# Step schedule of the mLSTM mixer: placing the two decay preparations of the second head pair's first head within the `(1, "v")` weight group

A Trainium2 kernel in raw Bass, reviewed for correctness before it was run.

## The reference

~~~python
import jax, jax.numpy as jnp
from jax import lax
import numpy as np
D_MODEL = 1024
BATCH = 1
SEQ = 512
DEPTH = 1
MIX_WIDTH = D_MODEL
CONV_WIDTH = MIX_WIDTH // 2
CONV_GROUPS = 8
CONV_K = 3
MLSTM_HEADS = 4
MLSTM_V_DIM = (MIX_WIDTH - CONV_WIDTH) // MLSTM_HEADS
MLSTM_QK_DIM = MLSTM_V_DIM // 2
CHUNK = 128
D_FF = 2816
FFN_RESIDUAL_SCALE = 0.5
EPS = 1e-6
NEG_INF = -1e30
IN_SIZES = (CONV_WIDTH, CONV_WIDTH, CONV_WIDTH,
            MLSTM_HEADS * MLSTM_QK_DIM, MLSTM_HEADS * MLSTM_QK_DIM,
            MLSTM_HEADS * MLSTM_V_DIM, MLSTM_HEADS * MLSTM_V_DIM,
            2 * MLSTM_HEADS, 2 * MLSTM_HEADS)
W_IN_COLS = sum(IN_SIZES)
def rmsnorm(x, g):
    x32 = x.astype(jnp.float32)
    y = x32 * lax.rsqrt(jnp.mean(x32 * x32, axis=-1, keepdims=True) + EPS)
    return (y * g.astype(jnp.float32)).astype(x.dtype)
def swiglu(x, w_in, w_out):
    gate, up = jnp.split(x @ w_in, 2, axis=-1)
    return (jax.nn.silu(gate) * up) @ w_out
def mlstm_chunkwise(q, k, v, li, lf):
    B, H, S, DK = q.shape
    DV = v.shape[-1]
    NC = S // CHUNK
    q = q.reshape(B, H, NC, CHUNK, DK)
    k = k.reshape(B, H, NC, CHUNK, DK)
    v = v.reshape(B, H, NC, CHUNK, DV)
    li = li.reshape(B, H, NC, CHUNK)
    lf = lf.reshape(B, H, NC, CHUNK)
    b = jnp.cumsum(lf, axis=-1)
    g = b[..., -1]
    causal = jnp.tril(jnp.ones((CHUNK, CHUNK), dtype=bool))
    D = jnp.where(causal, b[..., :, None] - b[..., None, :] + li[..., None, :], NEG_INF)
    m_intra = jnp.max(D, axis=-1)
    w = g[..., None] - b + li
    m_chunk = jnp.max(w, axis=-1)
    e = jnp.exp(w - m_chunk[..., None])
    C_chunk = jnp.einsum('bhcl,bhclk,bhclv->bhckv', e, k, v)
    n_chunk = jnp.einsum('bhcl,bhclk->bhck', e, k)
    def step(carry, inp):
        C, n, m = carry
        g_c, Cc, nc, mc = inp
        m_new = jnp.maximum(g_c + m, mc)
        a = jnp.exp(g_c + m - m_new)
        s = jnp.exp(mc - m_new)
        C_new = a[..., None, None] * C + s[..., None, None] * Cc
        n_new = a[..., None] * n + s[..., None] * nc
        return (C_new, n_new, m_new), (C, n, m)
    init = (jnp.zeros((B, H, DK, DV), jnp.float32),
            jnp.zeros((B, H, DK), jnp.float32),
            jnp.full((B, H), NEG_INF, jnp.float32))
    xs = (jnp.moveaxis(g, 2, 0), jnp.moveaxis(C_chunk, 2, 0),
          jnp.moveaxis(n_chunk, 2, 0), jnp.moveaxis(m_chunk, 2, 0))
    _, (C_prev, n_prev, m_prev) = lax.scan(step, init, xs)
    C_prev = jnp.moveaxis(C_prev, 0, 2)
    n_prev = jnp.moveaxis(n_prev, 0, 2)
    m_prev = jnp.moveaxis(m_prev, 0, 2)
    m_inter = b + m_prev[..., None]
    m_t = jnp.maximum(m_inter, m_intra)
    P = jnp.exp(D - m_t[..., None]) * jnp.einsum('bhctk,bhcsk->bhcts', q, k)
    inter = jnp.exp(m_inter - m_t)
    numer = inter[..., None] * jnp.einsum('bhctk,bhckv->bhctv', q, C_prev) \
        + jnp.einsum('bhcts,bhcsv->bhctv', P, v)
    denom = inter * jnp.einsum('bhctk,bhck->bhct', q, n_prev) + jnp.sum(P, axis=-1)
    h = numer / jnp.maximum(jnp.abs(denom), jnp.exp(-m_t))[..., None]
    return h.reshape(B, H, S, DV)
def mixer(xn, w_in, conv_w, conv_b, gate_i_bias, gate_f_bias, head_gain, w_out):
    Bsz, S, _ = xn.shape
    H, DK, DV = MLSTM_HEADS, MLSTM_QK_DIM, MLSTM_V_DIM
    split_points = [int(p) for p in np.cumsum(IN_SIZES)[:-1]]
    bg, cg, hc, q, k, v, o, ig, fg = jnp.split(xn @ w_in, split_points, axis=-1)
    u = cg * hc
    u = lax.conv_general_dilated(u, conv_w[:, None, :].astype(u.dtype), window_strides=(1,),
                                 padding=[(1, 1)], dimension_numbers=('NWC', 'WIO', 'NWC'),
                                 feature_group_count=CONV_WIDTH)
    y_conv = bg * (u + conv_b.astype(u.dtype))
    def heads(t, d):
        return t.reshape(Bsz, S, H, d).transpose(0, 2, 1, 3).astype(jnp.float32)
    qh = heads(q, DK) * (DK ** -0.5)
    kh = heads(k, DK)
    vh = heads(v, DV)
    li = (ig.astype(jnp.float32) + gate_i_bias.astype(jnp.float32)).reshape(Bsz, S, 2, H).transpose(2, 0, 3, 1)
    lf = jax.nn.log_sigmoid(fg.astype(jnp.float32) + gate_f_bias.astype(jnp.float32)).reshape(Bsz, S, 2, H).transpose(2, 0, 3, 1)
    h_fwd = mlstm_chunkwise(qh, kh, vh, li[0], lf[0])
    flip = lambda t: jnp.flip(t, axis=2)
    h_bwd = flip(mlstm_chunkwise(flip(qh), flip(kh), flip(vh), flip(li[1]), flip(lf[1])))
    h = h_fwd + h_bwd
    h = h * lax.rsqrt(jnp.mean(h * h, axis=-1, keepdims=True) + EPS) \
        * head_gain.astype(jnp.float32).reshape(H, 1, DV)
    h = h.transpose(0, 2, 1, 3).reshape(Bsz, S, H * DV).astype(xn.dtype)
    y_mlstm = jax.nn.sigmoid(o) * h
    return jnp.concatenate([y_conv, y_mlstm], axis=-1) @ w_out
def first_inputs(seed: int = 0) -> dict:
    key = jax.random.key(seed)
    ks = jax.random.split(key, 20)
    H = MLSTM_HEADS
    def nrm(k, shape, scale):
        return jax.random.normal(k, shape, jnp.float32) * scale
    def gain(k, n):
        return 1.0 + 0.05 * jax.random.normal(k, (DEPTH, n), jnp.float32)
    f_bias = jnp.tile(jnp.linspace(3.0, 6.0, H, dtype=jnp.float32), 2)[None, :] + nrm(ks[12], (DEPTH, 2 * H), 0.1)
    return {
        'x': jax.random.normal(ks[0], (BATCH, SEQ, D_MODEL), jnp.float32),
        'norm_ffn1_pre': gain(ks[1], D_MODEL),
        'norm_ffn1_post': gain(ks[2], D_MODEL),
        'w_ffn1_in': nrm(ks[3], (DEPTH, D_MODEL, 2 * D_FF), D_MODEL ** -0.5),
        'w_ffn1_out': nrm(ks[4], (DEPTH, D_FF, D_MODEL), D_FF ** -0.5),
        'norm_mix_pre': gain(ks[5], D_MODEL),
        'norm_mix_post': gain(ks[6], D_MODEL),
        'w_mix_in': nrm(ks[7], (DEPTH, D_MODEL, W_IN_COLS), D_MODEL ** -0.5),
        'conv_w': nrm(ks[8], (DEPTH, CONV_K, CONV_WIDTH), CONV_K ** -0.5),
        'conv_b': nrm(ks[9], (DEPTH, CONV_WIDTH), 0.02),
        'gate_i_bias': nrm(ks[10], (DEPTH, 2 * H), 0.1),
        'gate_f_bias': f_bias,
        'mlstm_norm': gain(ks[11], H * MLSTM_V_DIM),
        'w_mix_out': nrm(ks[13], (DEPTH, MIX_WIDTH, D_MODEL), MIX_WIDTH ** -0.5),
        'norm_ffn2_pre': gain(ks[14], D_MODEL),
        'norm_ffn2_post': gain(ks[15], D_MODEL),
        'w_ffn2_in': nrm(ks[16], (DEPTH, D_MODEL, 2 * D_FF), D_MODEL ** -0.5),
        'w_ffn2_out': nrm(ks[17], (DEPTH, D_FF, D_MODEL), D_FF ** -0.5),
    }
def first_block(x, norm_ffn1_pre, norm_ffn1_post, w_ffn1_in, w_ffn1_out,
              norm_mix_pre, norm_mix_post, w_mix_in, conv_w, conv_b,
              gate_i_bias, gate_f_bias, mlstm_norm, w_mix_out,
              norm_ffn2_pre, norm_ffn2_post, w_ffn2_in, w_ffn2_out):
    for l in range(DEPTH):
        h = swiglu(rmsnorm(x, norm_ffn1_pre[l]), w_ffn1_in[l], w_ffn1_out[l])
        x = x + FFN_RESIDUAL_SCALE * rmsnorm(h, norm_ffn1_post[l])
        h = mixer(rmsnorm(x, norm_mix_pre[l]), w_mix_in[l], conv_w[l], conv_b[l],
                  gate_i_bias[l], gate_f_bias[l], mlstm_norm[l], w_mix_out[l])
        x = x + rmsnorm(h, norm_mix_post[l])
        h = swiglu(rmsnorm(x, norm_ffn2_pre[l]), w_ffn2_in[l], w_ffn2_out[l])
        x = x + FFN_RESIDUAL_SCALE * rmsnorm(h, norm_ffn2_post[l])
    return x
N_HEADS = 16
HEAD_DIM = D_MODEL // N_HEADS
D_ATTN = N_HEADS * HEAD_DIM
BLOCK_Q = 128
SB_SCALE = HEAD_DIM ** -0.5
POOL_WINDOWS = (2, 4, 8, 16)
N_POOL_GROUPS = len(POOL_WINDOWS)
D_POOL = D_MODEL
POOL_GROUP_DIM = D_POOL // N_POOL_GROUPS
SPLITS = (D_ATTN, D_ATTN, D_ATTN, D_ATTN, D_POOL, D_POOL, D_MODEL, D_MODEL)
IN_COLS = sum(SPLITS)
def rms_norm(x, gain):
    xf = x.astype(jnp.float32)
    y = xf * lax.rsqrt(jnp.mean(xf * xf, axis=-1, keepdims=True) + EPS)
    return (y * gain.astype(jnp.float32)).astype(x.dtype)
def stick_breaking_attention(q, k, v):
    S = q.shape[2]
    outs = []
    for i in range(S // BLOCK_Q):
        q0, q1 = i * BLOCK_Q, (i + 1) * BLOCK_Q
        qb = q[:, :, q0:q1]
        kb = k[:, :, :q1]
        vb = v[:, :, :q1]
        z = jnp.einsum('bhqd,bhkd->bhqk', qb, kb).astype(jnp.float32) * SB_SCALE
        q_pos = jnp.arange(q0, q1)[:, None]
        k_pos = jnp.arange(q1)[None, :]
        mask = k_pos < q_pos
        log_1m_beta = jnp.where(mask, -jax.nn.softplus(z), 0.0)
        suffix = lax.cumsum(log_1m_beta, axis=3, reverse=True) - log_1m_beta
        w = jnp.where(mask, jnp.exp(jax.nn.log_sigmoid(z) + suffix), 0.0)
        outs.append(jnp.einsum('bhqk,bhkd->bhqd', w.astype(vb.dtype), vb))
    return jnp.concatenate(outs, axis=2)
def multiscale_causal_pool(u, pool_w, pool_scale):
    B, S, _ = u.shape
    uf = u.astype(jnp.float32)
    pos_count = jnp.arange(S) + 1
    diffs = []
    for g, win in enumerate(POOL_WINDOWS):
        ug = uf[:, :, g * POOL_GROUP_DIM:(g + 1) * POOL_GROUP_DIM]
        cs = jnp.cumsum(ug, axis=1)
        cs_shift = jnp.pad(cs, ((0, 0), (win, 0), (0, 0)))[:, :S]
        count = jnp.minimum(pos_count, win).astype(jnp.float32)[None, :, None]
        diffs.append((cs - cs_shift) / count - ug)
    d = jnp.stack(diffs, axis=2).astype(u.dtype)
    mixed = jnp.einsum('bsgc,gcd->bsgd', d, pool_w).reshape(B, S, D_POOL)
    return mixed * pool_scale
def hybrid_layer(x, c, norm_gain, w_ada, b_ada, w_in, pool_w, pool_scale,
                 w_branch_a, w_branch_b, w_out):
    B, S, D = x.shape
    mod = jax.nn.silu(c) @ w_ada + b_ada
    shift, scale, gate = jnp.split(mod, 3, axis=-1)
    h = rms_norm(x, norm_gain) * (1.0 + scale[:, None, :]) + shift[:, None, :]
    proj = h @ w_in
    offs = np.cumsum(SPLITS)[:-1].tolist()
    q, k, v, z_a, u, z_b, m_a, m_b = jnp.split(proj, offs, axis=-1)
    to_heads = lambda t: t.reshape(B, S, N_HEADS, HEAD_DIM).transpose(0, 2, 1, 3)
    attn = stick_breaking_attention(to_heads(q), to_heads(k), to_heads(v))
    attn = attn.transpose(0, 2, 1, 3).reshape(B, S, D_ATTN)
    p_a = (attn * jax.nn.silu(z_a)) @ w_branch_a
    pooled = multiscale_causal_pool(u, pool_w, pool_scale)
    p_b = (pooled * jax.nn.silu(z_b)) @ w_branch_b
    merged = jax.nn.sigmoid(m_a) * p_a + jax.nn.sigmoid(m_b) * p_b
    out = merged @ w_out
    return x + gate[:, None, :] * out
def second_inputs(seed: int = 0) -> dict:
    key = jax.random.key(seed)
    ks = jax.random.split(key, 13)
    f32 = jnp.float32
    nrm = lambda k, shape, s: jax.random.normal(k, shape, f32) * s
    return {
        "x": nrm(ks[0], (BATCH, SEQ, D_MODEL), 1.0),
        "c": nrm(ks[1], (BATCH, D_MODEL), 1.0),
        "norm_gain": 1.0 + nrm(ks[2], (DEPTH, D_MODEL), 0.05),
        "w_ada": nrm(ks[3], (DEPTH, D_MODEL, 3 * D_MODEL), 0.5 * D_MODEL ** -0.5),
        "b_ada": nrm(ks[4], (DEPTH, 3 * D_MODEL), 0.01),
        "w_in": nrm(ks[5], (DEPTH, D_MODEL, IN_COLS), D_MODEL ** -0.5),
        "pool_w": nrm(ks[6], (DEPTH, N_POOL_GROUPS, POOL_GROUP_DIM, POOL_GROUP_DIM), POOL_GROUP_DIM ** -0.5),
        "pool_scale": 1.0 + nrm(ks[7], (DEPTH, D_POOL), 0.1),
        "w_branch_a": nrm(ks[8], (DEPTH, D_ATTN, D_MODEL), D_ATTN ** -0.5),
        "w_branch_b": nrm(ks[9], (DEPTH, D_POOL, D_MODEL), D_POOL ** -0.5),
        "w_out": nrm(ks[10], (DEPTH, D_MODEL, D_MODEL), D_MODEL ** -0.5),
        "final_gain": 1.0 + nrm(ks[11], (D_MODEL,), 0.05),
    }
def second_block(x, c, norm_gain, w_ada, b_ada, w_in, pool_w, pool_scale,
              w_branch_a, w_branch_b, w_out, final_gain):
    for l in range(DEPTH):
        x = hybrid_layer(x, c, norm_gain[l], w_ada[l], b_ada[l], w_in[l], pool_w[l],
                         pool_scale[l], w_branch_a[l], w_branch_b[l], w_out[l])
    return rms_norm(x, final_gain)
def setup_inputs(seed=0):
    out = dict(first_inputs(seed))
    for name, value in second_inputs(seed + 1).items():
        if name != "x":
            out[name + "_2"] = value
    return out
def reference(
    x, norm_ffn1_pre, norm_ffn1_post, w_ffn1_in, w_ffn1_out, norm_mix_pre, norm_mix_post,
    w_mix_in, conv_w, conv_b, gate_i_bias, gate_f_bias, mlstm_norm, w_mix_out, norm_ffn2_pre,
    norm_ffn2_post, w_ffn2_in, w_ffn2_out, c_2, norm_gain_2, w_ada_2, b_ada_2, w_in_2, pool_w_2,
    pool_scale_2, w_branch_a_2, w_branch_b_2, w_out_2, final_gain_2,
):
    x = first_block(
        x, norm_ffn1_pre, norm_ffn1_post, w_ffn1_in, w_ffn1_out, norm_mix_pre, norm_mix_post,
        w_mix_in, conv_w, conv_b, gate_i_bias, gate_f_bias, mlstm_norm, w_mix_out,
        norm_ffn2_pre, norm_ffn2_post, w_ffn2_in, w_ffn2_out,
    )
    return second_block(
        x, c_2, norm_gain_2, w_ada_2, b_ada_2, w_in_2, pool_w_2, pool_scale_2, w_branch_a_2,
        w_branch_b_2, w_out_2, final_gain_2,
    )
_drawn_inputs = setup_inputs
def setup_inputs(seed=0):
    import zlib
    import numpy as np
    out = dict(_drawn_inputs(seed))
    spreads = {}
    factors = {'conv_b': 4.475,
     'gate_i_bias': 8.0,
     'mlstm_norm': 3.189,
     'norm_ffn2_post': 3.614,
     'norm_gain_2': 8.0,
     'b_ada_2': 8.0,
     'pool_scale_2': 8.0}
    for name, (base, spread) in spreads.items():
        noise = np.random.default_rng([zlib.crc32(name.encode()), seed]).standard_normal(out[name].shape)
        drawn = base * np.exp(spread * noise) if base else spread * noise
        out[name] = __import__('jax').numpy.asarray(drawn.astype(out[name].dtype))
    for name, factor in factors.items():
        out[name] = (out[name] * factor).astype(out[name].dtype)
    return out
~~~

## The kernel before

This version passed the check below.

Parts that the change does not touch are left out, as marked.

~~~python
import concourse.bass as bass
from concourse import mybir
from contextlib import ExitStack
fp32 = mybir.dt.float32
f32r = mybir.dt.float32r
bf16 = mybir.dt.bfloat16
ALU = mybir.AluOpType
ACT = mybir.ActivationFunctionType
AX = mybir.AxisListType
P = 128
T = 512
TB = T // P
D = 1024
KD = D // P
FF = 2816
KF = FF // P
SLOT = 2048
CB = SLOT // KD
EPS = 1e-6
NEG = -1e30
ORDER = [7, 6, 5, 4, 0, 1, 2, 3]
PAIR = [6, 4, 0, 2]
COLS = slice(0, T // 2), slice(T // 2, T)
HEADS = 4
DK = 64
DV = 128
CONV = 512
QO, KO, VO, OO, GO = 3 * CONV, 3 * CONV + 256, 3 * CONV + 512, 3 * CONV + 1024, 3 * CONV + 1536
PAIRS = 8
WINDOWS = (2, 4, 8, 16)
ZSCALE = 0.125
NFI = 2 * FF // CB
NFO = KF // 2
S_F1I = 0
S_F1O = S_F1I + NFI
S_MIX = S_F1O + NFO
S_MO = S_MIX + 12
S_F2I = S_MO + 4
S_F2O = S_F2I + NFI
S_ATT = S_F2O + NFO
S_POOL = S_ATT + 2 * PAIRS
S_FIN = S_POOL + 9
S_OUT = S_FIN + 16
S_END = S_OUT + 4
POOL_ORDER = [("u", 0), ("u", 1), ("z", 0), ("u", 2), ("z", 1), ("u", 3), ("z", 2), ("z", 3)]
MIXER = [(0, "qk", {6: [("spread",)], 7: [("rows", 0)]}),
         (0, "v", {}),
         (0, "cg", {0: [("rows", 2)], 4: [("S", 0, 0, 0), ("S", 0, 0, 1)], 5: [("S", 0, 0, 2), ("S", 0, 0, 3), ("cols",)], 6: [("prep", 0, 0, 0)],
                    7: [("vt", 0, 0), ("vt", 0, 1), ("prep", 0, 0, 1), ("weigh", 0, 0, 0)]}),
         (0, "o", {0: [("weigh", 0, 0, 1)], 2: [("mm", 0, 0, 0), ("div", 0, 0, 0)], 3: [("S", 0, 1, 0)],
                   4: [("mm", 0, 0, 1), ("S", 0, 1, 1), ("div", 0, 0, 1)], 5: [("S", 0, 1, 2), ("prep", 0, 1, 0)], 6: [("S", 0, 1, 3)],
                   7: [("prep", 0, 1, 1), ("weigh", 0, 1, 0)]}),
         (1, "qk", {0: [("weigh", 0, 1, 1)], 2: [("mm", 0, 1, 0), ("div", 0, 1, 0)], 4: [("mm", 0, 1, 1), ("div", 0, 1, 1)],
                    5: [("hn", 0, 0)], 6: [("hn", 0, 1)]}),
         (1, "v", {0: [("hx", 0, 0), ("hx", 0, 1)], 2: [("prep", 1, 0, 0)], 5: [("prep", 1, 0, 1)], 6: [("S", 1, 0, 0), ("S", 1, 0, 1)],
                   7: [("S", 1, 0, 2), ("hy", 0, 0)]}),
         (0, "hc", {0: [("S", 1, 0, 3), ("hy", 0, 1), ("weigh", 1, 0, 0), ("weigh", 1, 0, 1)], 1: [("hz", 0, 0), ("hz", 0, 1)], 3: [("vt", 1, 0), ("vt", 1, 1)],
                    4: [("mm", 1, 0, 0), ("S", 1, 1, 0), ("div", 1, 0, 0)], 5: [("S", 1, 1, 1)], 6: [("mm", 1, 0, 1), ("S", 1, 1, 2), ("div", 1, 0, 1)],
                    7: [("S", 1, 1, 3), ("prep", 1, 1, 0)]}),
         (0, "bg", {0: [("prep", 1, 1, 1), ("weigh", 1, 1, 0)], 1: [("weigh", 1, 1, 1)], 4: [("mm", 1, 1, 0), ("div", 1, 1, 0)],
                    5: [("conv", 0)], 6: [("mm", 1, 1, 1), ("div", 1, 1, 1), ("hn", 1, 0)], 7: [("hn", 1, 1)]}),
         (1, "o", {2: [("hx", 1, 0), ("hx", 1, 1)], 6: [("hy", 1, 0)], 7: [("hy", 1, 1)]}),
         (1, "cg", {0: [("hz", 1, 0)], 1: [("hz", 1, 1)], 2: [("split", 0)], 4: [("split", 1)]}),
         (1, "hc", {}),
         (1, "bg", {0: [("conv", 1)]})]
V_STEPS = {1: [("sums",)], 2: [("spread",), ("ada", 0)], 3: [("ada", 1), ("ada", 2)], 4: [("ada", 3)], 5: [("ada", 4)], 6: [("ada", 5)]}
WORK = {}
for _, _, during in MIXER:
    for k in sorted(during):
        for step in during[k]:
            if step[0] in ("S", "cols", "vt", "hy"):
                WORK[step] = len(WORK) + 1
MIX_OUT = (0, 2, 3, 1)
MIX_READ = {entry[:2]: n + 1 for n, entry in enumerate(MIXER)}
ATT_PE = {0: [("Q", 0, 0), ("Q", 0, 1), ("PV", 1), ("V",)], 1: [("Q", 0, 2)], 2: [("Q", 0, 3)], 4: [("T", 0, 0), ("Q", 1, 0)],
          5: [("T", 0, 1)], 7: [("Q", 1, 1), ("T", 0, 2), ("Q", 1, 2)], 8: [("T", 0, 3)], 9: [("Q", 1, 3)],
          10: [("PV", 0), ("T", 1, 0)], 12: [("T", 1, 1)], 13: [("T", 1, 2)], 15: [("T", 1, 3)]}
ATT_ACT = {0: [("v2",), ("Q", 0, 0), ("sum", 1), ("Q", 0, 1), ("hi", 0, 0), ("V",)], 1: [("Q", 0, 2)], 2: [("Q", 0, 3), ("gah",)],
           4: [("T", 0, 0), ("hi", 0, 1), ("Q", 1, 0)], 5: [("T", 0, 1)], 7: [("T", 0, 2), ("sz",), ("Q", 1, 1)],
           8: [("T", 0, 3), ("Q", 1, 2)], 9: [("Q", 1, 3), ("k own",), ("hi", 1, 0)], 10: [("T", 1, 0), ("hi", 1, 1)],
           12: [("T", 1, 1), ("q own",), ("sum", 0)], 13: [("T", 1, 2), ("k other",)], 15: [("T", 1, 3)]}
ATT_DVE = {0: [("Q", 0, 0), ("sum", 1), ("gate",), ("Q", 0, 1), ("lo", 0, 0), ("V",)], 1: [("Q", 0, 2)],
           4: [("T", 0, 0), ("Q", 0, 3)], 5: [("T", 0, 1), ("lo", 0, 1), ("Q", 1, 0)], 7: [("T", 0, 2), ("zs",), ("Q", 1, 1)],
           8: [("T", 0, 3), ("Q", 1, 2)], 9: [("Q", 1, 3), ("gal",)], 10: [("T", 1, 0), ("lo", 1, 0)],
           12: [("T", 1, 1), ("k low",), ("sum", 0)], 13: [("T", 1, 2), ("q low",)], 15: [("T", 1, 3), ("lo", 1, 1)]}
ATT_LATE = ("PV", 1), ("sum", 1), ("gate",), ("gah",), ("gal",)
class Chain:
    def __init__(self, engine, sem):
        self.engine, self.sem, self.base, self.n, self.i, self.per = engine, sem, 0, 0, None, 0
    def enter(self, i, per, start=0):
        self.base, self.n, self.i, self.per = self.base + self.n - start * per, 0, i, per
    def leave(self, end):
        assert self.n == self.per, self.n
        self.base, self.n, self.i = self.base + end * self.per, 0, None
    def link(self, instruction):
        self.n += 1
        at = self.base + self.n
        if self.i is not None:
            at = self.i * self.per + at
        instruction.then_inc(self.sem, 1)
        self.engine.wait_ge(self.sem, at)
def program(nc, a, out):
    with ExitStack() as ctx:
        keep = ctx
        def sb(name, shape, dt=fp32, where=None):
            return (where or keep).enter_context(nc.sbuf_tensor(name, shape, dt))
        def sem(name):
            return ctx.enter_context(nc.semaphore(name))
        xT = sb("xT", [P, KD, T])
        ah = sb("ah", [P, KD, T], f32r)
        al = sb("al", [P, KD, T], f32r)
        raw = [sb(f"raw{i}", [P, SLOT]) for i in range(2)]
        wh = [sb(f"wh{i}", [P, SLOT], f32r) for i in range(2)]
        wl = [sb(f"wl{i}", [P, SLOT], f32r) for i in range(2)]
        sq = sb("sq", [P, 2, T])
        rstd = sb("rstd", [P, T])
        r4 = sb("r4", [P, TB])
        acc = sb("acc", [P, T])
        scrap = sb("scrap", [P, 4])
        tt = sb("tt", [P, 2, T])
        ident = sb("ident", [P, P])
        ones = sb("ones", [P, P])
        maskF = sb("maskF", [P, P])
        maskB = sb("maskB", [P, P])
        identb = sb("identb", [P, P], bf16)
        maskS = sb("maskS", [P, P], bf16)
        zero1 = sb("zero1", [P, 1])
        par_rows = sb("par_rows", [P, P])
        par = sb("par", [P, P])
        gbias = sb("gbias", [P, 1])
        gw = sb("gw", [P, KD, 16])
        sc = sb("sc", [P, KD])
        mod = sb("mod", [P, 24])
        gmod = sb("gmod", [P, KD])
        cT = sb("cT", [P, 2, TB, 64])
        d4 = sb("d4", [P, 2, TB // 2])
        h4 = sb("h4", [P, HEADS, TB])
        invc = sb("invc", [P, 4, 16])
        h7 = sb("h7", [P, T])
        room = sb("room", [P, 32])
        with ExitStack() as phase:
            hid = sb("hid", [P, KF, T], where=phase)
            sg = sb("sg", [P, 2, T], where=phase)
            gt = sb("gt", [P, 2, T], where=phase)
            rh = sb("rh", [P, 2, 2, T], f32r, where=phase)
            rl = sb("rl", [P, 2, 2, T], f32r, where=phase)
            ada_raw = sb("ada_raw", [P, KD, P], where=phase)
            ada = sb("ada", [P, 3 * D], where=phase)
        with ExitStack() as phase:
            xtok = sb("xtok", [P, TB, D], where=phase)
        with ExitStack() as phase:
            outS = sb("outS", [P, TB, D], where=phase)
        with ExitStack() as phase:
            with ExitStack() as inner:
                gh = sb("gh", [P, KD, P], f32r, where=inner)
                gl = sb("gl", [P, KD, P], f32r, where=inner)
            with ExitStack() as inner:
                yh = sb("yh", [P, 2, 2, T], f32r, where=inner)
                yl = sb("yl", [P, 2, 2, T], f32r, where=inner)
            E = sb("E", [P, 2, TB, T], where=phase)
            Sx = sb("Sx", [P, TB, T], where=phase)
            Mb = sb("Mb", [P, 4, T], where=phase)
            mrow = sb("mrow", [64, T], where=phase)
            erow = sb("erow", [64, T], where=phase)
            vT = sb("vT", [P, 2, T], where=phase)
            vS = sb("vS", [P, 2, TB, P + 1], where=phase)
            ux = sb("ux", [P, 2, T + 2], where=phase)
            gap = sb("gap", [P, 48], where=phase)
            qS = sb("qS", [P, T], where=phase)
            kS = sb("kS", [P, T], where=phase)
            cgS = sb("cgS", [P, 2, T], where=phase)
            with ExitStack() as inner:
                ql = sb("ql", [P, 2, T], f32r, where=inner)
            ct = sb("ct", [P, 2, T], where=phase)
            sgo = sb("sgo", [P, HEADS, T], where=phase)
            hs = sb("hs", [P, 2, T], where=phase)
            yA = sb("yA", [P, 4, T], where=phase)
            with ExitStack() as inner:
                k2m = sb("k2m", [P, 2, T], f32r, where=inner)
                q2m = sb("q2m", [P, 2, T], f32r, where=inner)
            yB = sb("yB", [P, 4, T], where=phase)
        dt_, dg = h7, acc[:].rearrange("p (b t) -> p b t", t=P)
        y_unit = yA[:, 0:2, :], yB[:, 0:2, :], yA[:, 2:4, :], yB[:, 2:4, :]
        rsq = sq[:, 0, :]
        zrow, lrow = E[:, 0, 0, :], E[:, 0, 1, :]
        frow, brow, crow = E[0:64, 0, 2, :], E[0:64, 0, 3, :], E[0:64, 1, 0, :]
        with ExitStack() as phase:
            gah = sb("gah", [P, KD, T], f32r, where=phase)
            gal = sb("gal", [P, KD, T], f32r, where=phase)
            with ExitStack() as inner:
                wTh = sb("wTh", [P, TB, T], f32r, where=inner)
                wTl = sb("wTl", [P, TB, T], f32r, where=inner)
                Gc = sb("Gc", [P, P * TB * (TB + 1) // 2 + 64], where=inner)
                Wt = sb("Wt", [P, P * TB * (TB + 1) // 2], where=inner)
                vph = sb("vph", [P, 2, TB, P], f32r, where=inner)
                vp = sb("vp", [P, 2, TB, P], f32r, where=inner)
                zs = sb("zs", [P, T], where=inner)
                ga = sb("ga", [P, T], where=inner)
                be = sb("be", [P, 2, T], where=inner)
                g1 = sb("g1", [P, 2, T], where=inner)
                q2 = sb("q2", [P, 2, T], f32r, where=inner)
                k2 = sb("k2", [P, 2, T], f32r, where=inner)
                kl = sb("kl", [P, 2, T], f32r, where=inner)
            dh = sb("dh", [P, KD, T], f32r, where=phase)
            dl = sb("dl", [P, KD, T], f32r, where=phase)
            with ExitStack() as inner:
                zb = sb("zb", [P, KD, T], where=inner)
                uS = sb("uS", [P, 2, T], where=inner)
                p1 = sb("p1", [P, 2, T], where=inner)
            mg = sb("mg", [P, KD, T], where=phase)
            sm = sb("sm", [P, 2, T], where=phase)
            sn = sb("sn", [P, 2, T], where=phase)
        sb2, m1, p2, m2, sz = tt, tt, sq, sq, h7
        pvl, v2 = acc, rstd
        ps = ctx.enter_context(nc.psum_tensor("ps", [P, 8, T], fp32))
        raw_full = [sem(f"raw_full{i}") for i in range(2)]
        hi_done, lo_done, hi_front = sem("hi_done"), sem("lo_done"), sem("hi_front")
        raw_first, hi_first, lo_first = sem("raw_first"), sem("hi_first"), sem("lo_first")
        slot_used = sem("slot_used")
        x_in, par_in = [sem(f"x_in{b}") for b in range(TB)], sem("par_in")
        gates_in = sem("gates_in")
        const_done, par_cols, par_ready = sem("const_done"), sem("par_cols"), sem("par_ready")
        xt_mm = sem("xt_mm")
        x_ready = sem("x_ready")
        x_act = sem("x_act")
        x_odd = sem("x_odd")
        sq_done, acc_step, sum_done = sem("sq_done"), sem("acc_step"), sem("sum_done")
        var_done, rstd_done, rb_done = sem("var_done"), sem("rstd_done"), sem("rb_done")
        bank_done = sem("bank_done")
        gt_done, ut_done = sem("gt_done"), sem("ut_done")
        t_done, ah_done, a_ready = sem("t_done"), sem("ah_done"), sem("a_ready")
        silu_done, hid_ready = sem("silu_done"), sem("hid_ready")
        rhi_done, rlo_done = sem("rhi_done"), sem("rlo_done")
        h7_done = sem("h7_done")
        ev_done, rs_done = sem("ev_done"), sem("rs_done")
        sc_done, ada_in, ada_step, ada_mm, mod_done = sem("sc_done"), sem("ada_in"), sem("ada_step"), sem("ada_mm"), sem("mod_done")
        act_self, dve_self, pool_self = sem("act_self"), sem("dve_self"), sem("pool_self")
        gpad, gw_hi, gw_lo, gate_mm = sem("gpad"), sem("gw_hi"), sem("gw_lo"), sem("gate_mm")
        edges = sem("edges")
        z_done, abs_done, ln_done, rows_done, erow_done = sem("z_done"), sem("abs_done"), sem("ln_done"), sem("rows_done"), sem("erow_done")
        mrow_done = sem("mrow_done")
        wk_mm, wk_free = sem("wk_mm"), sem("wk_free")
        pf_done, so_done = sem("pf_done"), sem("so_done")
        zr_done, qk_hi, qk_lo = sem("zr_done"), sem("qk_hi"), sem("qk_lo")
        row_out = sem("row_out")
        row_in = [sem(f"row_in{u}") for u in range(4)]
        dg_done, E_done, p_ready = sem("dg_done"), sem("E_done"), sem("p_ready")
        u_mm, h_done, hr_done, hsr_done, hn_done = sem("u_mm"), sem("h_done"), sem("hr_done"), sem("hsr_done"), sem("hn_done")
        y_done = sem("y_done")
        att_init = sem("att_init")
        vp_done = sem("vp_done")
        pv_low, pv_sum = sem("pv_low"), sem("pv_sum")
        q_mm, sig_done, w_done, t_mm, thi_done, tlo_done = sem("q_mm"), sem("sig_done"), sem("w_done"), sem("t_mm"), sem("thi_done"), sem("tlo_done")
        v_mm, vhi_done, vlo_done, pv_mm, ga_done, gah_done, gal_done = sem("v_mm"), sem("vhi_done"), sem("vlo_done"), sem("pv_mm"), sem("ga_done"), sem("gah_done"), sem("gal_done")
        qe_done, ke_done, ve_done, sz_done, zs_done = sem("qe_done"), sem("ke_done"), sem("ve_done"), sem("sz_done"), sem("zs_done")
# ... lines 256 to 282 left out
        WMI, WMO = wview("w_mix_in"), wview("w_mix_out")
        WHI, WHO = wview("w_in_2"), wview("w_out_2")
        WBA, WBB = wview("w_branch_a_2"), wview("w_branch_b_2")
        WAD = wview("w_ada_2")
        PWV = a["pool_w_2"].rearrange("o g (k p) c -> p (o g k) c", p=P)
        evacuated = {slot: (pf_done, n) for slot, n in MIX_READ.items()}
        R_F1, R_MO, R_F2, R_OUT = 0, NFO, NFO + 4, 2 * NFO + 4
        HALVED = {1: 0, 3: 1}
        BANKS = {0: 0, 1: 15, 2: 30, 3: 37}
# ... lines 292 to 295 left out
        X_DVE = 5
        FIRST, OTHER = slice(SLOT // 2, SLOT), slice(0, SLOT // 2)
        XB = {0: 0, 1: X_DVE, 2: X_DVE + 2, 3: X_DVE + 4, 4: X_DVE + 8}
        XO = {1: 0, 2: 6, 3: 12}
        ACC = {0: 0, 1: 6, 2: 10, 3: 12, 4: 16, 5: 22, 6: 28, 7: 31}
        NORM = {0: 0, 1: 1, 2: 3, 3: 4, 4: 6, 5: 7, 6: 8, 7: 9}
        READY = {0: 0, 1: 8, 2: 24, 3: 40}
        T_OF = {1: 0, 3: 1, 5: 2, 6: 3, 7: 4}
        OUT_ORDER = ORDER[1:] + ORDER[:1]
        OUT_ACT, OUT_DVE = [4, 1, 7], [3, 5, 6, 0, 2]
# ... lines 306 to 311 left out
        HALF = slice(0, DK), slice(DK, 2 * DK)
# ... lines 313 to 328 left out
        spare = nc.dram_tensor("spare", (64, T), fp32, kind="Internal").ap()
# ... lines 330 to 498 left out
        def _(act):
# ... lines 500 to 662 left out
            def mixer_step(kind, *step):
# ... lines 664 to 680 left out
                elif kind == "vt":
                    act.wait_ge(u_mm, 4 * step[0])
                    from_work((kind, *step), vS[:, step[1], :, 0:P], lambda s: s.rearrange("p (b d) -> p b d", d=P))
                elif kind == "prep":
                    p, h, d = step
                    u, row = 4 * p + 2 * h + d, 32 * d + 2 * p + h
# ... lines 687 to 912 left out
        def _(dve):
# ... lines 914 to 1120 left out
            def mixer_step(kind, *step):
# ... lines 1122 to 1135 left out
                elif kind == "rows" and step[0] == 1:
# ... lines 1137 to 1148 left out
                    nc.vector.tensor_scalar(erow[:], erow[:], 88.0, None, ALU.min).then_inc(rows_done, 1)
                elif kind == "prep":
                    p, h, d = step
                    u = 4 * p + 2 * h + d
# ... lines 1153 to 1183 left out
                elif kind == "hn":
# ... lines 1185 to 1189 left out
                    nc.vector.reciprocal(mean, mean).then_inc(hr_done, 1)
                elif kind == "hx":
                    p, h = step
                    head = 2 * p + h
# ... lines 1194 to 1892 left out
def kernel(**inputs):
# ... lines 1894 to 1899 left out
    for name, value in inputs.items():
        value = np.ascontiguousarray(value)
        arrays["in_" + name] = value
        aps[name] = nc.dram_tensor("in_" + name, value.shape, m.dt.from_np(value.dtype), kind="ExternalInput").ap()
    out = nc.dram_tensor("out_0", (1, T, D), m.dt.float32, kind="ExternalOutput").ap()
# ... lines 1905 to 1907 left out
~~~

## The change

The `MIXER` table says which mLSTM step each engine runs beside each block of the mixer's input projection. The change retimes the two `prep` steps of pair 1, head 0 inside the `(1, "v")` group. The forward preparation runs one block earlier, and the backward one moves to the last block, next to the score steps and shortly before the `weigh` steps that use both. The aim is to even out the work between evacuations without changing the arithmetic.

~~~diff
--- before.py
+++ after.py
@@ -51,9 +51,9 @@
                    4: [("mm", 0, 0, 1), ("S", 0, 1, 1), ("div", 0, 0, 1)], 5: [("S", 0, 1, 2), ("prep", 0, 1, 0)], 6: [("S", 0, 1, 3)],
                    7: [("prep", 0, 1, 1), ("weigh", 0, 1, 0)]}),
          (1, "qk", {0: [("weigh", 0, 1, 1)], 2: [("mm", 0, 1, 0), ("div", 0, 1, 0)], 4: [("mm", 0, 1, 1), ("div", 0, 1, 1)],
                     5: [("hn", 0, 0)], 6: [("hn", 0, 1)]}),
-         (1, "v", {0: [("hx", 0, 0), ("hx", 0, 1)], 2: [("prep", 1, 0, 0)], 5: [("prep", 1, 0, 1)], 6: [("S", 1, 0, 0), ("S", 1, 0, 1)],
+         (1, "v", {0: [("hx", 0, 0), ("hx", 0, 1)], 1: [("prep", 1, 0, 0)], 7: [("prep", 1, 0, 1)], 6: [("S", 1, 0, 0), ("S", 1, 0, 1)],
                    7: [("S", 1, 0, 2), ("hy", 0, 0)]}),
          (0, "hc", {0: [("S", 1, 0, 3), ("hy", 0, 1), ("weigh", 1, 0, 0), ("weigh", 1, 0, 1)], 1: [("hz", 0, 0), ("hz", 0, 1)], 3: [("vt", 1, 0), ("vt", 1, 1)],
                     4: [("mm", 1, 0, 0), ("S", 1, 1, 0), ("div", 1, 0, 0)], 5: [("S", 1, 1, 1)], 6: [("mm", 1, 0, 1), ("S", 1, 1, 2), ("div", 1, 0, 1)],
                     7: [("S", 1, 1, 3), ("prep", 1, 1, 0)]}),
~~~

## The check

The check is the build for the chip, then a run in the instruction-level simulator with its race detector on. The run must end, and the outputs must be finite and agree with the reference within bounds. The ways it can end:

A. it passes
B. a data race: two accesses to the same memory (SBUF, PSUM or DRAM) that nothing orders, a PSUM bank conflict among them
C. a semaphore race: a wait that different increments can meet, or an increment or clear that is not ordered with a wait and can change what the wait sees
D. deadlock or hang: instructions wait on each other for ever, whether the build finds the cycle, the simulator stops, or the run times out
E. NaN or inf turns up in an output or on the way
F. wrong values: finite, but they differ from the reference by more than the check allows
G. a read of memory that was never written or still holds another tile's data, or an access out of bounds
H. the build refuses the kernel: no space, an operand or instruction that the hardware rules do not allow, or a check of the builder such as low-precision accumulation
I. the chip stops the program with an error

## The review, before the run

**What the table holds after the edit.** The entry is a Python dict literal: `{0: [...], 1: [("prep", 1, 0, 0)], 7: [("prep", 1, 0, 1)], 6: [...], 7: [("S", 1, 0, 2), ("hy", 0, 0)]}`. Key 7 appears twice. Python keeps the last value and raises nothing, so the group becomes:

- 0: `hx`, `hx`
- 1: `prep 1 0 0`
- 6: `S`, `S`
- 7: `S 1 0 2`, `hy 0 0`

`("prep", 1, 0, 1)` is gone, and no other entry of `MIXER` contains it. This is the place that deserves the least trust.

**Unit count.** `u = 4 * p + 2 * h + d` numbers the units 0 to 7. The removed step is u = 5. Units 0 to 4, 6 and 7 still have a `prep`, so there are seven preparations. All eight `weigh`, `mm` and `div` steps remain. If the ACT and DVE bodies both walk this table, both lose the step, and neither half of the handshake for unit 5 is emitted.

**Semaphores.** The bodies of `prep` and `weigh` are mostly left out. Both engines compute `u` from the tuple at the top of `prep`, and a visible wait is also a fixed count from the tuple: `act.wait_ge(u_mm, 4 * step[0])`. The natural targets for `dg_done`, `E_done` and `p_ready` are therefore u + 1, or the same scaled.

- After unit 4, `E_done` stands at five units.
- `("weigh", 1, 0, 1)` at `(0, "hc")` block 0 needs six.
- The next increment can only come from `("prep", 1, 1, 0)` at block 7 of that group.
- Before it stand `("mm", 1, 0, 1)` and `("div", 1, 0, 1)` at block 6, which need the weighted scores of unit 5.

The cycle is: `weigh` of unit 5 waits for an `E_done` that only the `prep` of unit 6 can supply. That `prep` sits behind the `div` of unit 5, which waits for its `mm`, which waits for that `weigh`. The shortfall also remains to the end, since unit 7 would need eight where seven exist. The Trainium skill's "Debugging Trainium Hangs" page lists an unsatisfiable set of semaphore waits among the usual kernel-level causes.

**Could it run on with stale data instead?** `E` has two slots. If the waits counted the preparations emitted so far rather than `u`, `weigh` of unit 5 would multiply by an old slot, probably what unit 3 left there, and give finite wrong values. The `u` arithmetic argues against that.

**Checked and found safe.**

- `WORK` is numbered over `sorted(during)` and counts only `S`, `cols`, `vt` and `hy`. Their order is unchanged, so `wk_mm` and `wk_free` numbering stays the same.
- `MIX_READ` and `evacuated` depend on group positions, which do not move.
- Writing key 7 before key 6 is harmless where keys are sorted, as the `WORK` loop does.
- `Chain` takes its base from what was emitted. Its `leave` assertion belongs to `enter`/`leave` regions, and the straight-line mixer steps give no sign of using them. A build refusal is unlikely.
- Moving `prep 1 0 0` from block 2 to block 1 keeps it after both `hx` steps and before its `weigh`. Its shared scratch, `acc` through `dg`, keeps the same order of users within each step list.
- No shape, dtype, PSUM bank or allocation changes, and no numerics change apart from the lost step.

**Race before the stall?** The scores in `Sx` for unit 5 should not be replaced until its `weigh` signals. That signal never comes, so later writers should block rather than overlap.

Chances: A 2%, B 2%, C 2%, D 86%, E 1%, F 4%, G 1%, H 2%, I 0%.

Forecast: D

## The result

The version deadlocked.

~~~text
DeadlockException: Deadlock detected!
simulate(): machine quiescent with 17 timeline(s) still parked — deadlock:
  core 0 I-139: parked on SemWait { wait: SyncWait { sync_type: semaphore, id: 103, ant_name: Some("lo_done"), wait_mode: sem_ge_imm, wait_value: Some(41), wait_reg: None }, receive_overhead_ns: 0 }
  core 0 I-2241: parked on SemWait { wait: SyncWait { sync_type: semaphore, id: 173, ant_name: Some("E_done"), wait_mode: sem_ge_imm, wait_value: Some(6), wait_reg: None }, receive_overhead_ns: 11 }
  core 0 I-4657: parked on SemWait { wait: SyncWait { sync_type: semaphore, id: 174, ant_name: Some("p_ready"), wait_mode: sem_ge_imm, wait_value: Some(6), wait_reg: None }, receive_overhead_ns: 12 }
  core 0 I-473: parked on SemWait { wait: SyncWait { sync_type: semaphore, id: 131, ant_name: Some("t_done"), wait_mode: sem_ge_imm, wait_value: Some(10), wait_reg: None }, receive_overhead_ns: 35 }
  core 0 I-475: parked on DeviceAcquire { device: Engine { engine: Pool, component: WAIT_STAGE }, role: OTHER, parts: DeviceParts { mask: 65535, mode: 0 } }
  core 0 I-477: parked on DeviceAcquire { device: Engine { engine: Pool, component: WAIT_STAGE }, role: OTHER, parts: DeviceParts { mask: 65535, mode: 0 } }
  core 0 I-479: parked on DeviceAcquire { device: Engine { engine: Pool, component: WAIT_STAGE }, role: OTHER, parts: DeviceParts { mask: 65535, mode: 0 } }
  core 0 I-481: parked on DeviceAcquire { device: Engine { engine: Pool, component: WAIT_STAGE }, role: OTHER, parts: DeviceParts { mask: 65535, mode: 0 } }
  core 0 I-483: parked on DeviceAcquire { device: Engine { engine: Pool, component: WAIT_STAGE }, role: OTHER, parts: DeviceParts { mask: 65535, mode: 0 } }
  core 0 I-485: parked on DeviceAcquire { device: Engine { engine: Pool, component: WAIT_STAGE }, role: OTHER, parts: DeviceParts { mask: 65535, mode: 0 } }
  core 0 I-486: parked on DeviceAcquire { device: Engine { engine: Pool, component: WAIT_STAGE }, role: OTHER, parts: DeviceParts { mask: 65535, mode: 0 } }
  core 0 I-487: parked on DeviceAcquire { device: Engine { engine: Pool, component: WAIT_STAGE }, role: OTHER, parts: DeviceParts { mask: 65535, mode: 0 } }
  core 0 I-492: parked on DeviceAcquire { device: Engine { engine: Pool, component: ISSUE_QUEUE }, role: OTHER, parts: DeviceParts { mask: 65535, mode: 0 } }
  core 0 I-928: parked on SemWait { wait: SyncWait { sync_type: semaphore, id: 174, ant_name: Some("p_ready"), wait_mode: sem_ge_imm, wait_value: Some(6), wait_reg: None }, receive_overhead_ns: 4 }
  Core 
~~~

## The repair

A later version passed the same check. Against the failing version:

~~~diff
--- before.py
+++ after.py
@@ -44,23 +44,23 @@
 S_END = S_OUT + 4
 POOL_ORDER = [("u", 0), ("u", 1), ("z", 0), ("u", 2), ("z", 1), ("u", 3), ("z", 2), ("z", 3)]
 MIXER = [(0, "qk", {6: [("spread",)], 7: [("rows", 0)]}),
          (0, "v", {}),
          (0, "cg", {0: [("rows", 2)], 4: [("S", 0, 0, 0), ("S", 0, 0, 1)], 5: [("S", 0, 0, 2), ("S", 0, 0, 3), ("cols",)], 6: [("prep", 0, 0, 0)],
                     7: [("vt", 0, 0), ("vt", 0, 1), ("prep", 0, 0, 1), ("weigh", 0, 0, 0)]}),
          (0, "o", {0: [("weigh", 0, 0, 1)], 2: [("mm", 0, 0, 0), ("div", 0, 0, 0)], 3: [("S", 0, 1, 0)],
                    4: [("mm", 0, 0, 1), ("S", 0, 1, 1), ("div", 0, 0, 1)], 5: [("S", 0, 1, 2), ("prep", 0, 1, 0)], 6: [("S", 0, 1, 3)],
                    7: [("prep", 0, 1, 1), ("weigh", 0, 1, 0)]}),
-         (1, "qk", {0: [("weigh", 0, 1, 1)], 2: [("mm", 0, 1, 0), ("div", 0, 1, 0)], 4: [("mm", 0, 1, 1), ("div", 0, 1, 1)],
+         (1, "qk", {0: [("weigh", 0, 1, 1)], 2: [("mm", 0, 1, 0), ("div", 0, 1, 0)], 3: [("prep", 1, 0, 0)], 4: [("mm", 0, 1, 1), ("div", 0, 1, 1)],
                     5: [("hn", 0, 0)], 6: [("hn", 0, 1)]}),
-         (1, "v", {0: [("hx", 0, 0), ("hx", 0, 1)], 1: [("prep", 1, 0, 0)], 7: [("prep", 1, 0, 1)], 6: [("S", 1, 0, 0), ("S", 1, 0, 1)],
+         (1, "v", {0: [("hx", 0, 0), ("hx", 0, 1)], 6: [("S", 1, 0, 0), ("S", 1, 0, 1)],
                    7: [("S", 1, 0, 2), ("hy", 0, 0)]}),
-         (0, "hc", {0: [("S", 1, 0, 3), ("hy", 0, 1), ("weigh", 1, 0, 0), ("weigh", 1, 0, 1)], 1: [("hz", 0, 0), ("hz", 0, 1)], 3: [("vt", 1, 0), ("vt", 1, 1)],
+         (0, "hc", {0: [("S", 1, 0, 3), ("hy", 0, 1), ("prep", 1, 0, 1), ("weigh", 1, 0, 0), ("weigh", 1, 0, 1)], 1: [("hz", 0, 0), ("hz", 0, 1)], 3: [("vt", 1, 0), ("vt", 1, 1)],
                     4: [("mm", 1, 0, 0), ("S", 1, 1, 0), ("div", 1, 0, 0)], 5: [("S", 1, 1, 1)], 6: [("mm", 1, 0, 1), ("S", 1, 1, 2), ("div", 1, 0, 1)],
                     7: [("S", 1, 1, 3), ("prep", 1, 1, 0)]}),
          (0, "bg", {0: [("prep", 1, 1, 1), ("weigh", 1, 1, 0)], 1: [("weigh", 1, 1, 1)], 4: [("mm", 1, 1, 0), ("div", 1, 1, 0)],
                     5: [("conv", 0)], 6: [("mm", 1, 1, 1), ("div", 1, 1, 1), ("hn", 1, 0)], 7: [("hn", 1, 1)]}),
          (1, "o", {2: [("hx", 1, 0), ("hx", 1, 1)], 6: [("hy", 1, 0)], 7: [("hy", 1, 1)]}),
          (1, "cg", {0: [("hz", 1, 0)], 1: [("hz", 1, 1)], 2: [("split", 0)], 4: [("split", 1)]}),
          (1, "hc", {}),
          (1, "bg", {0: [("conv", 1)]})]
 V_STEPS = {1: [("sums",)], 2: [("spread",), ("ada", 0)], 3: [("ada", 1), ("ada", 2)], 4: [("ada", 3)], 5: [("ada", 4)], 6: [("ada", 5)]}
~~~

## Why

**The fault.** The changed entry writes key 7 twice in one dict literal. First comes `7: [("prep", 1, 0, 1)]`, then `7: [("S", 1, 0, 2), ("hy", 0, 0)]`. Python keeps the last value without complaint, so the `prep` list is dropped when the literal is evaluated. No other `MIXER` entry holds `("prep", 1, 0, 1)`.

**The count.** By `u = 4 * p + 2 * h + d`, the lost step is unit 5. Units 0 to 4 are prepared before `(0, "hc")`. The next preparation in table order is `("prep", 1, 1, 0)`, unit 6, at block 7 of that group. Meanwhile `("weigh", 1, 0, 1)` stands at block 0 of the same group.

The tool shows an instruction parked on `E_done` with `wait_value: Some(6)`. Six is u + 1 for unit 5, and only five preparations precede that `weigh`. The bodies of `weigh` and of most of `prep` are not printed. One `E_done` increment per unit is therefore inferred from this match.

**Why unit 6 does not fill the gap.** Two instructions are parked on `p_ready` with value 6, which reads as "six units weighed".

- In table order after the starved `weigh` come `("S", 1, 1, 0)` at block 4, then `("mm", 1, 0, 1)` and `("div", 1, 0, 1)` at block 6, and only then `("prep", 1, 1, 0)` at block 7.
- `mm` of unit 5 needs the weighted scores, so it is one likely `p_ready` waiter.
- `Sx` is declared `[P, TB, T]`, with no second slot. An `S` step of the next head must wait until both directions of the present head are weighed, so it is the other likely waiter.

Each lies before the preparation of unit 6. The `weigh` of unit 5 therefore waits for an increment of `E_done`, while, on this reading, the engine that would give the next one is held earlier in its own code by a `p_ready` that this same `weigh` must raise.

**The rest of the message.** The waits on `lo_done` and `t_done` and the instructions parked on the Pool engine fit weight and normalisation work backing up behind the stall. The printed message lists 14 of the 17 parked timelines and breaks off, so it does not settle each one.

**The repair.** The line that cures it is `(0, "hc")` block 0, where `("prep", 1, 0, 1)` appears again, ahead of `("weigh", 1, 0, 1)`. That gives eight preparations for eight weighings. The duplicate key is removed from `(1, "v")` in the same edit, so key 7 there holds only its `S` and `hy` steps. This cures the fault, because the missing work is emitted again and no wait was weakened.

Moving `("prep", 1, 0, 0)` to block 3 of `(1, "qk")` has nothing to do with the deadlock, since that step was present in the failing version too. It is a retiming, and it passed together with the cure.

**Smallest repair.** One key 7 with both lists joined, such as `7: [("prep", 1, 0, 1), ("S", 1, 0, 2), ("hy", 0, 0)]`, is the least edit that restores the step (not run). Putting the preparations back at blocks 2 and 5 gives the version that passed.

**Not settled.** The evidence does not show which engine each instruction parked on a semaphore belongs to. It also does not show whether `prep 1 0 0` at block 1 and `prep 1 0 1` at block 7 would have passed had both been emitted.

## On a chip

The fault would harm a chip too: the increment is absent from the instruction stream, so the engines would wait until the execute times out. This rests on the code and on the Trainium skill's "Debugging Trainium Hangs" page, which names unsatisfiable semaphore waits as a usual cause of kernel-level hangs.

## The review in hindsight

The review was right. The step that decided it was reading the table as Python evaluates it: "Key 7 appears twice. Python keeps the last value and raises nothing". It then counted seven preparations against eight `weigh` steps. Its prediction that `E_done` stands at five where six is needed agrees with the tool's `wait_value: Some(6)`.

There is one small gap and one claim without support. The review draws the cycle through `mm` and `div` at block 6, which the table order supports, but `("S", 1, 1, 0)` at block 4 stands nearer, ahead of `("prep", 1, 1, 0)`. Its own closing remark that writers of `Sx` "should block" pointed there, and the two parked waits on `p_ready` at 6 fit that reading. It also lists as safe that the scratch for `prep 1 0 0` "keeps the same order of users". That rests on bodies which are not printed, and the run does not decide it.

## What to carry to other kernels

When a schedule is a dict literal, look for repeated keys after every edit that moves a step, because the earlier value vanishes without a message. Count each kind of step over the whole table and compare the partners: here eight `weigh` steps stood against seven `prep` steps. If waits count units, one lost producer step leaves the count one short for its consumer. A later producer may sit behind that same consumer, as here, or it may meet the count in the lost step's place and let the consumer read the wrong data.
